# A change to a kernel

A Trainium2 kernel in raw Bass. Each change is traced through the code before it is run; then its result is given, and at the end why.

## The inputs

From the reference program:

~~~python
D_MODEL = 1024
BATCH = 1
SEQ = 512
DEPTH = 1
PLE_DIM = 256
D_FF = 2816
EPS = 1e-6
MLA_HEADS = 8
MLA_Q_RANK = 256
MLA_KV_RANK = 256
MLA_NOPE = 64
MLA_ROPE = 32
MLA_V = 64
ROPE_THETA = 10000.0
Q_BLOCK = 128
ML_HEADS = 4
ML_QK = 64
ML_V = 128
ML_CHUNK = 128
CONV_W = 5
N_DIR = 2
MLA_OUT = MLA_HEADS * MLA_V
ML_OUT = ML_HEADS * ML_V
IN_SPLITS = (MLA_Q_RANK, MLA_KV_RANK, MLA_ROPE, ML_HEADS * ML_QK, ML_HEADS * ML_QK, ML_OUT,
             N_DIR * ML_HEADS, N_DIR * ML_HEADS, ML_OUT, 2 * D_MODEL)
IN_WIDTH = sum(IN_SPLITS)
kernel_name = 'hybrid_mla_mlstm_macaron_encoder'
~~~

The reference program's inputs, by name, type and shape:

~~~text
x: float32 [1, 512, 1024]
p: float32 [1, 1, 512, 256]
positions: int32 [1, 512]
ffn1_pre_norm: float32 [1, 1024]
ffn1_post_norm: float32 [1, 1024]
ffn1_w_gate: float32 [1, 1024, 2816]
ffn1_w_up: float32 [1, 1024, 2816]
ffn1_w_down: float32 [1, 2816, 1024]
mix_pre_norm: float32 [1, 1024]
mix_post_norm: float32 [1, 1024]
w_in: float32 [1, 1024, 4144]
mla_q_norm: float32 [1, 256]
mla_kv_norm: float32 [1, 256]
mla_w_uq: float32 [1, 256, 768]
mla_w_uk: float32 [1, 256, 512]
mla_w_uv: float32 [1, 256, 512]
ml_conv_w: float32 [1, 5, 512]
ml_conv_b: float32 [1, 512]
ml_i_bias: float32 [1, 2, 4]
ml_f_bias: float32 [1, 2, 4]
ml_head_norm: float32 [1, 512]
w_branch_mla: float32 [1, 512, 1024]
w_branch_ml: float32 [1, 512, 1024]
w_out: float32 [1, 1024, 1024]
ffn2_pre_norm: float32 [1, 1024]
ffn2_post_norm: float32 [1, 1024]
ffn2_w_gate: float32 [1, 1024, 2816]
ffn2_w_up: float32 [1, 1024, 2816]
ffn2_w_down: float32 [1, 2816, 1024]
ple_pre_norm: float32 [1, 1024]
ple_post_norm: float32 [1, 1024]
ple_w_proj: float32 [1, 256, 1024]
ple_w_gate: float32 [1, 1024, 1024]
~~~

## The kernel

This version passes the check below. Parts that the changes do not touch are left out, as marked.

~~~python
from contextlib import ExitStack
import numpy as np
import concourse.bass as bass
from concourse import mybir
ALU = mybir.AluOpType
ACT = mybir.ActivationFunctionType
AX = mybir.AxisListType
F32 = mybir.dt.float32
F32R = mybir.dt.float32r
I32 = mybir.dt.int32
P = 128
S = 512
D = 1024
KD = D // P
TB = S // P
F = 2816
KF = F // P
# ... lines 18 to 21 left out
MLH, MLQK, MLV = 4, 64, 128
CONV = 5
# ... lines 24 to 38 left out
CQ = DN1 + KF
SPC = CQ + 4
MQK = SPC + 1
UQ = MQK + 4
# ... lines 43 to 53 stand in the diff
EP = DN2 + KF
PG = EP + 2
# ... lines 56 to 62 stand in the diff
    VEC[_name] = NVEC
    NVEC += _rows
YBANK = [4, 5, 6, 7, 0, 1, 2, 3]
# ... lines 66 to 78 left out
def block_build(nc, w, const, out, ctx):
# ... lines 80 to 88 left out
    v_hi = sb("v_hi", [P, KD, S], F32R)
    v_lo = sb("v_lo", [P, KD, S], F32R)
# ... lines 91 to 94 left out
    ones = sb("ones", [P, P])
# ... lines 96 to 98 left out
    scratch = sb("scratch", [P, 4, S])
# ... lines 100 to 103 left out
    def ar(name, shape, kb, dt=F32):
        return at(name, shape, dt, A0 + int(kb * KB))
# ... lines 106 to 116 left out
    gates_a = ar("gates_a", [P, 8, S], 0)
# ... lines 118 to 130 left out
    oT_hi = ar("oT_hi", [P, 4, S], 16.5, F32R)
    oT_lo = ar("oT_lo", [P, 4, S], 24.5, F32R)
    gates_b = ar("gates_b", [P, 8, S], 32.5)
    V = ar("V", [P, TB, S], 48.5)
    og = ar("og", [P, TB, S], 56.5)
    HS = ar("HS", [P, TB, S], 64.5)
    K_tm = ar("K_tm", [P, TB, 256], 72.5)
# ... lines 138 to 144 stand in the diff
    pT_hi = ar("pT_hi", [P, 2, S], 40, F32R)
    pT_lo = ar("pT_lo", [P, 2, S], 44, F32R)
    o_sb = ar("o_sb", [P, TB, D], 50)
    B = [ctx.enter_context(nc.psum_tensor(f"bank{i}", [P, S], F32)) for i in range(8)]
# ... lines 149 to 156 left out
    rc = scol(4)
# ... lines 158 to 166 left out
    den = scol(8)
    hsq = scol(16)
# ... lines 169 to 172 left out
    D8 = [scol(32), scol(32)]
    def sem(name):
# ... lines 175 to 181 stand in the diff
    ang_ready, cs_ready = sem("ang_ready"), sem("cs_ready")
    out_stored = sem("out_stored")
    class Signals(dict):
# ... lines 185 to 187 left out
        def __missing__(self, name):
            self[name] = sem(f"{self.prefix}_{name}")
            return self[name]
    class Boundary:
# ... lines 192 to 201 left out
        def wait(self, eng, name, value):
            eng.wait_ge(self.signals[name], sum(self.PER[name][:self.n]) + value)
    bs = [Boundary(n) for n in range(5)]
    def three(o, ws, a_hi, a_lo, start, stop):
        whi, wlo = ws
        nc.tensor.matmul(o, whi, a_hi, start=start, stop=False)
        nc.tensor.matmul(o, whi, a_lo, start=False, stop=False)
        return nc.tensor.matmul(o, wlo, a_hi, start=False, stop=stop)
    def three_tm(o, ws, a_hi, a_lo, start, stop):
        whi, wlo = ws
        nc.tensor.matmul(o, a_hi, whi, start=start, stop=False)
        nc.tensor.matmul(o, a_hi, wlo, start=False, stop=False)
        return nc.tensor.matmul(o, a_lo, whi, start=False, stop=stop)
    def wv(n, a, b):
        s = n % RING
        return w_hi[:, s, a:b], w_lo[:, s, a:b]
# ... lines 218 to 233 left out
    def hi_upto(act, n):
        while hi_next[0] <= min(n, CHUNKS - 1):
            split_hi(act, hi_next[0])
            hi_next[0] += 1
    def lo_upto(dve, n):
        while lo_next[0] <= min(n, CHUNKS - 1):
            split_lo(dve, lo_next[0])
            lo_next[0] += 1
    def act_after(act, n):
        hi_upto(act, n + 3)
        act.wait_ge(w_used, n + 1)
    def dve_after(dve, n):
        lo_upto(dve, n + 3)
        dve.wait_ge(w_used, n + 1)
# ... lines 248 to 273 left out
    def col(name, m):
        c = VEC[name] + m
        return cols[:, c:c + 1]
    def bcast_rows(o, c, last_only=True):
        for tb in range(TB):
# ... lines 279 to 282 left out
        for tb in range(TB):
# ... lines 284 to 334 left out
    def v_tiles_act(act, n, pre):
        b = bs[n]
        for m in range(KD):
            b.wait(act, "h_ready", m + 1)
            nc.scalar.activation(v_hi[:, m, :], h[:, m, :], ACT.Copy, scale=pre(m)).then_inc(b["vhi_ready"], 1)
            if m >= 4:
                b.wait(act, "h_acc", m - 3)
            nc.scalar.activation(scratch[:, m % 4, :], h[:, m, :], ACT.Square).then_inc(b["hsq_ready"], 1)
    def h_squares_pool(pool, n):
        b = bs[n]
        for m in range(KD):
            b.wait(pool, "hsq_ready", m + 1)
            if m == 0:
                nc.gpsimd.tensor_copy(sqacc[:], scratch[:, 0, :]).then_inc(b["h_acc"], 1)
            else:
                b.wait(pool, "h_acc", m)
                nc.gpsimd.tensor_tensor(sqacc[:], sqacc[:], scratch[:, m % 4, :], ALU.add).then_inc(b["h_acc"], 1)
    def lead_pe(pe, n, N):
        b = bs[n]
# ... lines 354 to 365 stand in the diff
                b.wait(pe, "h_acc", KD)
                token_sums(B[HSTAT_BANK], sqacc).then_inc(b["h2_ready"], 1)
        b.wait(pe, "r2_ready", 1)
        bcast_rows(B[R2_BANK], rc).then_inc(b["r2b_ready"], 1)
    def lead_dve(dve, n, N):
        b = bs[n]
        lo_upto(dve, N + 4)
        b.wait(dve, "h2_ready", 1)
        rsqrt(dve, rc, B[HSTAT_BANK][:, 0:TB], TB, 1.0 / D).then_inc(b["r2_ready"], 1)
        lo_upto(dve, N + 5)
        b.wait(dve, "r2b_ready", 1)
        nc.vector.tensor_copy(r_b[:], B[R2_BANK][:]).then_inc(b["rb_ready"], 1)
        b.wait(dve, "rb_ready", 1)
    def lead_act(act, n, N):
        hi_upto(act, N + 5)
    def ffn(n, N, DN, wg, wu, wd):
        gate0, silu0 = sem(f"f{n}_gate0"), sem(f"f{n}_silu0")
        gate_scaled, silu_done = sem(f"f{n}_gate_scaled"), sem(f"f{n}_silu_done")
        silu_r, prod_done = sem(f"f{n}_silu_r"), sem(f"f{n}_prod_done")
        phi, prod_ready = sem(f"f{n}_phi"), sem(f"f{n}_prod_ready")
        NI = F // 256
# ... lines 387 to 393 stand in the diff
            for j in range(4):
                if N + j >= RING:
                    sp.wait_ge(w_lo_done, N + j - RING + 1)
                sp_load(sp, 0, j)
            with sp.Fori(1, NI) as i:
                for j in range(4):
                    sp.wait_ge(w_lo_done, 4 * i + (N + j - RING + 1))
                    sp_load(sp, i, j)
            def down(k, j):
                m = DN + j
                sp.wait_ge(w_lo_done, k + (DN - RING + 1))
                sp.dma_start(w_raw[:, m % RING, :], wd[0, bass.ds(k * P, P), :]).then_inc(w_loaded[m % RING], 16)
            with sp.Fori(0, KF // 4) as i:
                for j in range(4):
                    down(4 * i + j, j)
            for j in range(KF // 4 * 4, KF):
# ... lines 410 to 416 stand in the diff
                    if j == 0:
                        pe.wait_ge(gate_scaled, 2 * i)
                    if j == 2:
                        pe.wait_ge(prod_done, 2 * i)
                    for kk in range(4):
                        k = 4 * (j % 2) + kk
# ... lines 423 to 426 left out
                    last.then_inc(w_used, 1)
            def down(k, j, first=False, final=False):
                pe.wait_ge(w_lo_done, k + (DN + 1))
                ph = prod_hi[:, k, :] if isinstance(k, int) else prod_hi[:, bass.ds(k, 1), :].rearrange("p a s -> p (a s)")
                pl = prod_lo[:, k, :] if isinstance(k, int) else prod_lo[:, bass.ds(k, 1), :].rearrange("p a s -> p (a s)")
                for m in range(KD):
                    if first and m == 4:
                        pe.wait_ge(gate_scaled, 2 * NI)
# ... lines 435 to 439 left out
                last.then_inc(w_used, 1)
            pe.wait_ge(prod_ready, 2 * (NI - 1))
            for k in range(4):
                down(k, k, first=(k == 0))
# ... lines 444 to 446 left out
            pe.wait_ge(prod_ready, 2 * NI)
            for k in range(KF // 4 * 4, KF):
# ... lines 449 to 455 stand in the diff
                                        ALU.mult).then_inc(gate0 if first else gate_scaled, 1)
            for f in range(2):
                dve.wait_ge(silu0 if first else silu_done, (f + 1) if first else 2 * i + (f - 1))
                nc.vector.tensor_tensor(scratch[:, f, :], scratch[:, f, :], r_b[:], ALU.mult).then_inc(silu_r, 1)
        def ups_dve(dve, i, first):
            dve.wait_ge(w_used, 4 * i + (N + 4))
            for f in range(2):
# ... lines 463 to 465 left out
                nc.vector.tensor_tensor(scratch[:, 2 + f, :], B[(6 if first else 2) + f][:], scratch[:, f, :],
                                        ALU.mult).then_inc(prod_done, 1)
            for f in range(2):
                dve.wait_ge(phi, 2 * i + (f + 1))
                o = prod_lo[:, 2 * i + f, :] if first else prod_lo[:, bass.ds(2 * i + f, 1), :].rearrange("p a s -> p (a s)")
# ... lines 471 to 482 stand in the diff
                gates_dve(dve, i, False)
                split_lo(dve, N + 6, i)
# ... lines 485 to 490 left out
        def silu_act(act, i, first):
            for f in range(2):
                act.wait_ge(gate0 if first else gate_scaled, (f + 1) if first else 2 * i + (f + 1))
                nc.scalar.activation(scratch[:, f, :], scratch[:, f, :], ACT.Silu).then_inc(silu0 if first else silu_done, 1)
        def phi_act(act, i, first):
            for f in range(2):
                act.wait_ge(prod_done, 2 * i + (f + 1))
                o = prod_hi[:, 2 * i + f, :] if first else prod_hi[:, bass.ds(2 * i + f, 1), :].rearrange("p a s -> p (a s)")
                nc.scalar.activation(o, scratch[:, 2 + f, :], ACT.Copy).then_inc(phi, 1)
# ... lines 500 to 529 left out
    ms = Signals("mix")
    w_in = w["w_in"]
    def sp_chunk(sp, n, pieces):
        if n >= RING:
            sp.wait_ge(w_lo_done, n - RING + 1)
        for dst, src in pieces:
            sp.dma_start(dst, src).then_inc(w_loaded[n % RING], 16)
    def raw(n):
        return w_raw[:, n % RING, :]
    def cols4(sp, n, wt, half, c0):
        sp_chunk(sp, n, [(raw(n).rearrange("p (k c) -> p k c", k=4),
                          wt[0, half * 512:half * 512 + 512, c0:c0 + 256].rearrange("(k p) c -> p k c", p=P))])
    def cols2(sp, n, wt, r0, c0):
        sp_chunk(sp, n, [(raw(n).rearrange("p (k c) -> p k c", k=2),
# ... lines 544 to 550 stand in the diff
                           (r[:, :, 96:112], wk[:, :, C_KR + 16:C_KR + 32]),
                           (r[:, :, 112:128], wk[:, :, C_KR:C_KR + 16]),
                           (r[:, :, 0:8], wk[:, :, C_I:C_I + 8]),
                           (r[:, :, 32:40], wk[:, :, C_F:C_F + 8])])
        for j in range(4):
            cols4(sp, MQK + j, w_in, j % 2, C_MQ + 256 * (j // 2))
        for j in range(2):
# ... lines 558 to 561 left out
            sp.wait_ge(w_lo_done, UQ + j - RING + 1)
# ... lines 563 to 565 left out
            for dst, src in pcs:
                sp.dma_start(dst, src).then_inc(w_loaded[s], 16)
        cols2(sp, UK, w["mla_w_uk"], 0, 0)
        cols2(sp, UV, w["mla_w_uv"], 0, 0)
# ... lines 570 to 582 stand in the diff
            cols4(sp, WO + j, w["w_out"], j % 2, 256 * (j // 2))
    MQB = [1, 2, 3, 4]
# ... lines 585 to 587 left out
    def fm_pair(pe, n, half, banks, a_hi, a_lo, ktiles):
        pe.wait_ge(w_lo_done, n + 1)
        for kk in range(4):
            k = 4 * half + kk
            for f in range(2):
                c = kk * 256 + f * P
                last = three(B[banks[f]][:], wv(n, c, c + P), a_hi[:, k, :], a_lo[:, k, :], k == 0, k == ktiles - 1)
        last.then_inc(w_used, 1)
    def q_padded(hh, c):
        return (mqk if hh % 2 == 0 else tbuf)[:, hh // 2, c * P:(c + 1) * P]
    def mixer_pe(pe):
        lead_pe(pe, 1, CQ)
        pe.wait_ge(w_lo_done, SPC + 1)
# ... lines 601 to 643 left out
        for tb in range(TB):
# ... lines 645 to 664 left out
        for hd in range(HEADS + 1):
# ... lines 666 to 683 left out
            if hd < HEADS:
                if hd % 2 == 0 and hd >= 2:
# ... lines 686 to 691 stand in the diff
            if j >= 2:
                pe.wait_ge(ms["oT_split"], j - 1)
# ... lines 694 to 719 stand in the diff
            for c in range(TB):
                last = nc.tensor.transpose(B[2 + d][:, c * P:(c + 1) * P], scratch[:, d, c * P:(c + 1) * P], ident[:])
            last.then_inc(ms["RQ_T"], 1)
        pe.wait_ge(ms["mqk_done"], 6)
        for pr in range(2):
# ... lines 725 to 735 stand in the diff
        pe.wait_ge(ms["decb"], 4)
        def mb(u):
# ... lines 738 to 753 left out
        for u in range(8):
            d, c = units[u]
# ... lines 756 to 761 stand in the diff
            first, final = u < 2, u >= 6
            pe.wait_ge(ms["Sm"], u + 1)
            if not final:
                pe.wait_ge(ms["Kp"], u + 1)
            if u >= 1:
                pe.wait_ge(ms["den"], u)
# ... lines 768 to 780 left out
            if not final:
                for pr in range(2):
                    last = nc.tensor.matmul(B[6][:, 72 + pr:73 + pr], kp[pr], ones[:, 0:1], start=True, stop=True)
            last.then_inc(ms["num"], 1)
            if not final:
                for pr in range(2):
# ... lines 787 to 792 stand in the diff
                pe.wait_ge(ms["bT_split"], j - 1)
            for tb in range(TB):
                last = nc.tensor.transpose(B[3 + j % 2][:, tb * P:(tb + 1) * P], HS[:, tb, j * P:(j + 1) * P], ident[:])
# ... lines 796 to 812 stand in the diff
        wc = VEC["ml_conv_w"]
        for j in range(CONV):
            sc = cols[:, wc + 4 * j + ct:wc + 4 * j + ct + 1]
            src = conv_in[:, ct, j:j + S]
            if j == 0:
                ins = nc.vector.tensor_scalar(o, src, sc, None, ALU.mult)
# ... lines 819 to 826 left out
    def mixer_dve(dve):
        lead_dve(dve, 1, CQ)
# ... lines 829 to 835 stand in the diff
            dve.wait_ge(ms["cq_hi"], t + 1)
            g = col("mla_q_norm", t) if t < 2 else col("mla_kv_norm", t - 2)
            nc.vector.scalar_tensor_tensor(cq_lo[:, t, :], cq_t[:, t, :], g, cq_hi[:, t, :].bitcast(F32), ALU.mult,
                                           ALU.subtract).then_inc(ms["cq_split"], 1)
        dve_after(dve, SPC)
# ... lines 841 to 885 left out
                nc.vector.tensor_tensor(gates_a[:, 2 * g + f, :], B[f][:], r_b[:], ALU.mult).then_inc(ms["ga"], 1)
        for hd in range(HEADS + 1):
# ... lines 888 to 904 left out
            if hd < HEADS:
                lo_upto(dve, GAC + hd + 3)
                if hd < 4:
                    conv_tile(dve, hd)
        o_out(HEADS - 1)
        for j in range(4):
# ... lines 911 to 922 stand in the diff
                return ap if d == 0 else ap[:, ::-1]
            RQ = scratch[:, d, :]
# ... lines 925 to 942 left out
            nc.vector.tensor_tensor(dcy[d][0:8, :], mc[d][0:8, :], mlast, ALU.subtract).then_inc(ms["dcy"], 1)
            dlink(dve, nc.vector.tensor_tensor(v4(RQ[32:40, :]), mc[d][0:8, :, None].broadcast_to([8, TB, P]), v4(M),
                                               ALU.subtract))
            dlink(dve, nc.vector.scalar_tensor_tensor(RQ[64:72, :], bb, -1.0, M, ALU.mult, ALU.subtract))
            nc.vector.tensor_tensor(v4(RQ[96:104, :]), v4(RQ[0:8, :]),
# ... lines 948 to 954 stand in the diff
                                    ident[0:8, None, 0:8].broadcast_to([8, 4, 8]),
# ... lines 956 to 961 stand in the diff
            if u >= 2:
                dve.wait_ge(ms["num"], u - 1)
            for hh in range(MLH):
                nc.vector.scalar_tensor_tensor(scratch[:, u % 2, hh * P:(hh + 1) * P], B[2][:, hh * P:(hh + 1) * P],
                                               cx[:, d, c, 0, 4 * d + hh:4 * d + hh + 1], maskbig[:, d, :],
                                               ALU.subtract, ALU.max).then_inc(ms["Ebig"], 1)
        def gb_out(g):
            dve_after(dve, GBC + 2 * g + 1)
            for f in range(2):
                nc.vector.tensor_tensor(gates_b[:, 2 * g + f, :], B[f][:], r_b[:], ALU.mult).then_inc(ms["gb"], 1)
# ... lines 972 to 985 stand in the diff
            tmp, dn4 = scratch[:, 2 + u % 2, :], den[:, 4 * (u % 2):4 * (u % 2) + 4]
            inter = cx[:, d, c, 1, 4 * d:4 * d + 4]
            floor = cx[:, d, c, 2, 4 * d:4 * d + 4]
# ... lines 989 to 999 left out
            nc.vector.reciprocal(dn4, dn4).then_inc(ms["den"], 1)
            if u < 6:
                dve.wait_ge(ms["Cps"], u + 1)
                for hh in range(MLH):
                    b0, pr = 64 * (hh % 2), hh // 2
                    src = B[5][b0:b0 + 64, 256 * pr + P * (hh % 2):256 * pr + P * (hh % 2) + P]
                    st = C[b0:b0 + 64, d, pr, :]
                    if u < 2:
                        nc.vector.tensor_copy(st, src).then_inc(ms["Cnew"], 1)
                    else:
                        dc = decb[b0:b0 + 64, 8 * d + 2 * c + pr:8 * d + 2 * c + pr + 1]
                        nc.vector.scalar_tensor_tensor(st, st, dc, src, ALU.mult, ALU.add).then_inc(ms["Cnew"], 1)
                for pr in range(2):
# ... lines 1013 to 1015 left out
                    else:
                        dc = decb[:, 8 * d + 2 * c + pr:8 * d + 2 * c + pr + 1]
# ... lines 1018 to 1024 stand in the diff
        for tb in range(TB):
            for hh in range(MLH):
                o = HS[:, tb, hh * P:(hh + 1) * P]
# ... lines 1028 to 1038 stand in the diff
                                    ALU.subtract).then_inc(ms["mixed"], 1)
        for g in range(4):
            dve_after(dve, BB + g)
# ... lines 1042 to 1048 stand in the diff
                dve.wait_ge(ms["mx_t"], m + 1)
                if m >= 1:
                    mix_lo(m - 1)
        mix_lo(7)
    def mixer_act(act):
        lead_act(act, 1, CQ)
        bs[1].wait(act, "h_acc", KD)
        for t in range(4):
# ... lines 1057 to 1059 left out
            nc.scalar.activation(cq_hi[:, t, :], cq_t[:, t, :], ACT.Copy, scale=g).then_inc(ms["cq_hi"], 1)
            nc.scalar.activation(scratch[:, t, :], cq_t[:, t, :], ACT.Square).then_inc(ms["cq_sq"], 1)
# ... lines 1062 to 1064 left out
        alink(act, nc.scalar.activation(x, x, ACT.Exp, scale=-1.0))
        nc.scalar.activation(x, x, ACT.Ln, bias=1.0).then_inc(ms["f_ln"], 1)
        act_after(act, UV)
        for tb in range(TB):
            nc.scalar.activation(Vm[:, tb, :], B[VB[tb]][:], ACT.Copy, scale=rq[:, 4 + tb:5 + tb]).then_inc(ms["Vm_done"], 1)
        for hd in range(HEADS + 1):
            for b in range(TB):
# ... lines 1072 to 1074 left out
                if hd < HEADS:
                    s = 4 * hd + b
                    act.wait_ge(ms["nb"], s + 1)
                    nc.scalar.activation(Pm[:, b, :], B[2 + s % 3][:], ACT.Exp, bias=nb[:, b:b + 1],
                                         scale=rqs[:, b:b + 1], accum_out=sums[:, s:s + 1]).then_inc(ms["exp"], 1)
                if hd >= 1 and b % 2 == 0:
                    nc.scalar.activation(PT[:, 0, :], B[5][:], ACT.Copy).then_inc(ms["pt_even"], 1)
            if hd < HEADS:
                hi_upto(act, GAC + hd + 3)
        for j in range(4):
            act.wait_ge(ms["oTT"], j + 1)
            nc.scalar.activation(oT_hi[:, j, :], B[5 + j % 2][:], ACT.Copy).then_inc(ms["oT_hi"], 1)
# ... lines 1087 to 1093 stand in the diff
                                 bias=col("ml_conv_b", ct)).then_inc(ms["mqk_done"], 1)
# ... lines 1095 to 1107 stand in the diff
            nc.scalar.activation(cx[:, d, :, 0, :], src[:, :, 0, 0:8], ACT.Copy).then_inc(ms["cx"], 1)
            nc.scalar.activation(cx[:, d, :, 1:4, :], src[:, :, 1:4, 0:8], ACT.Exp).then_inc(ms["cx"], 1)
        for pr in range(2):
            act.wait_ge(ms["kT_T"], pr + 1)
            nc.scalar.activation(K_tm[:, :, pr * P:(pr + 1) * P], v4(B[4 + 3 * pr][:]), ACT.Copy).then_inc(ms["K_tm"], 1)
        act.wait_ge(ms["decb_ps"], 1)
# ... lines 1114 to 1139 stand in the diff
            nc.scalar.activation(v_hi[:, m, :], gates_b[:, m, :], ACT.Copy).then_inc(ms["mixhi"], 1)
    HN_ORDER = [c for _, c in UNITS[4:]]
    def mixer_pool(pool):
# ... lines 1143 to 1154 stand in the diff
            nc.gpsimd.memset(tbuf[0:64, ct, :], 0.0).then_inc(ms["q_split"], 1)
            pool.wait_ge(ms["q_split"], 3 * ct + 2)
            nc.gpsimd.memset(mqk[64:128, ct, :], 0.0).then_inc(ms["q_split"], 1)
            pool.wait_ge(ms["q_split"], 3 * ct + 3)
        pool.wait_ge(ms["cx"], 4)
        pool.wait_ge(ms["K_tm"], 2)
        for u in range(9):
            if u < 6:
# ... lines 1163 to 1165 left out
                nc.gpsimd.tensor_tensor(v4(sqacc[:, 256 * (u % 2):256 * (u % 2) + 256]), v4(K_tm[:, c, :]),
                                        cx[:, d, c, 3, 4 * d:4 * d + 4][:, :, None].broadcast_to([P, MLH, MLQK]),
                                        ALU.mult).then_inc(ms["Kp"], 1)
            if u >= 1:
                x = u - 1
                d, c = UNITS[x]
                pool.wait_ge(ms["den"], x + 1)
# ... lines 1173 to 1175 left out
                    nc.gpsimd.tensor_tensor(v4(HS[:, c, :]), tmp, rd, ALU.mult).then_inc(ms["hs"], 1)
# ... lines 1177 to 1179 left out
                    nc.gpsimd.tensor_tensor(HS[:, c, :], HS[:, c, :], scratch[:, 2 + x % 2, :], ALU.add).then_inc(ms["hs"], 1)
# ... lines 1181 to 1206 left out
    def pT_act(act):
        for k in range(2):
            act.wait_ge(ps["pT"], k + 1)
            nc.scalar.activation(pT_hi[:, k, :], B[EB[k]][:], ACT.Copy).then_inc(ps["pT_hi"], 1)
    def pT_dve(dve):
        for k in range(2):
            dve.wait_ge(ps["pT_hi"], k + 1)
            nc.vector.tensor_tensor(pT_lo[:, k, :], B[EB[k]][:], pT_hi[:, k, :].bitcast(F32),
                                    ALU.subtract).then_inc(ps["pT_split"], 1)
    def e_act(act, i):
        hi_upto(act, EP + i + 3)
        act.wait_ge(w_used, EP + i + 1)
        for q in range(4):
            nc.scalar.activation(e_sb[:, 4 * i + q, :], B[EB[q]][:], ACT.Copy).then_inc(ps["e_out"], 1)
    def gate_pe(pe):
        pe.wait_ge(ps["e_out"], 8)
        lead_pe(pe, 3, PG)
        bs[3].wait(pe, "rb_ready", 1)
        for g in (2, 3):
            for half in range(2):
                fm_pair(pe, PG + 2 * g + half, half, [2 * (g - 2), 2 * (g - 2) + 1], v_hi, v_lo, KD)
# ... lines 1228 to 1234 stand in the diff
            nc.vector.tensor_tensor(ys[:, m, :], ys[:, m, :], e_sb[:, m, :], ALU.mult).then_inc(ps["gy"], 1)
        for m in range(KD):
            scale(m)
# ... lines 1238 to 1293 left out
    def _(sp):
        sp.dma_start(ident[:], const["ident"]).then_inc(consts_in, 16)
        sp.dma_start(x_tm[:], w["x"][0].rearrange("(b p) d -> p b d", p=P)).then_inc(x_in, 16)
        r = 0
        for name, rows in VEC_ROWS:
            src = w[name][0]
            src = src.rearrange("j (m p) -> (j m) p", p=P) if name == "ml_conv_w" else src.rearrange("(m p) -> m p", p=P)
            sp.dma_start(vec_rows[r:r + rows, :], src).then_inc(consts_in, 16)
            r += rows
        sp.dma_start(ifb[0:8, 0:1], w["ml_i_bias"].rearrange("a d h -> (d h) a")).then_inc(consts_in, 16)
# ... lines 1304 to 1310 stand in the diff
        for i in range(2):
            sp.dma_start(p_tm[i][:], w["p"][0, 0, 256 * i:256 * i + 256].rearrange("(b p) d -> p b d", p=P)).then_inc(p_in, 16)
# ... lines 1313 to 1319 stand in the diff
            sp.dma_start(out[0, :, q * 256:(q + 1) * 256].rearrange("(b p) d -> p b d", p=P),
                         o_sb[:, :, q * 256:(q + 1) * 256]).then_inc(out_stored, 16)
        sp.wait_ge(out_stored, 64)
    @block.gpsimd
    def _(pool):
        nc.gpsimd.memset(ones[:], 1.0).then_inc(ones_made, 1)
        h_squares_pool(pool, 0)
        h_squares_pool(pool, 1)
        bs[1].wait(pool, "y_sum", KD)
# ... lines 1329 to 1460 left out
~~~

## The check

Each version is built for the chip and then run in the instruction-level simulator with its race detector on. The run must end, and the outputs must be finite and agree with the reference within bounds. A version can fail by a data race, a semaphore race, a deadlock, NaN or inf, wrong values, a read of memory that it has not written, or a refusal by the build. The simulator fills memory that was never written with NaN and refuses most reads of bytes that still belong to an earlier tile. The race detector takes semaphore waits and drains, with what follows from them, as order. Queue order serves between TensorE's matmuls and transposes, except in the row-tile case below; on another engine it does not order a compute instruction's write after an earlier compute instruction's read, whatever the distance. It also counts as data races, when nothing orders them, two engines on one PSUM bank and 32-partition quadrant, reads included; two matmuls from different row tiles of one tiling mode into one bank and quadrant; and two Pool instructions in which different Q7 cores both read or both write the same 16 partitions, the cores being counted from each operand's start partition. A wait on an engine's compute instruction covers its earlier compute instructions. Most reads of SBUF or PSUM bytes last written under another tensor's name are refused, padding included.

## Change 1, to the kernel above

~~~diff
--- before.py
+++ after.py
@@ -43,11 +43,11 @@
 UK = UQ + 2
 UV = UK + 1
 GAC = UV + 1
-BA = GAC + 8
-MV = BA + 4
+MV = GAC + 8
 MO = MV + 4
 GBC = MO + 4
-BB = GBC + 8
+BA = GBC + 8
+BB = BA + 4
 WO = BB + 4
 UP2 = WO + 8
 DN2 = UP2 + UPN
@@ -56,7 +56,8 @@
 CHUNKS = PG + 8
 VEC_ROWS = [("ffn1_pre_norm", 8), ("ffn1_post_norm", 8), ("mix_pre_norm", 8), ("mix_post_norm", 8),
             ("ffn2_pre_norm", 8), ("ffn2_post_norm", 8), ("ple_pre_norm", 8), ("ple_post_norm", 8),
-            ("mla_q_norm", 2), ("mla_kv_norm", 2), ("ml_conv_b", 4), ("ml_conv_w", 4 * CONV)]
+            ("mla_q_norm", 2), ("mla_kv_norm", 2), ("ml_conv_b", 4), ("ml_conv_w", 4 * CONV),
+            ("ml_head_norm", 4)]
 VEC = {}
 NVEC = 0
 for _name, _rows in VEC_ROWS:
@@ -138,7 +139,9 @@
     C = ar("C", [P, 2, 2, P], 84.5)
     maskbig = ar("maskbig", [P, 2, P], 86.5)
     Mrows = ar("Mrows", [P, S], 88)
-    headnorm = ar("headnorm", [P, S], 94)
+    hn_junk = ar("hn_junk", [P, S], 94)
+    bT_hi = ar("bT_hi", [P, 4, S], 48.5, F32R)
+    bT_lo = ar("bT_lo", [P, 4, S], 76.5, F32R)
     cx = ar("cx", [P, 2, TB, 4, 8], 96)
     e_sb = ar("e_sb", [P, KD, S], 20)
     p_tm = [ar("p_tm0", [P, 2, PLE], 88), ar("p_tm1", [P, 2, PLE], 94)]
@@ -175,7 +178,7 @@
         return ctx.enter_context(nc.semaphore(name))
     w_loaded = [sem(f"w_loaded{s}") for s in range(RING)]
     w_hi_done, w_lo_done, w_used = sem("w_hi_done"), sem("w_lo_done"), sem("w_used")
-    consts_in, x_in, p_in, pos_in, late_in = sem("consts_in"), sem("x_in"), sem("p_in"), sem("pos_in"), sem("late_in")
+    consts_in, x_in, p_in, pos_in = sem("consts_in"), sem("x_in"), sem("p_in"), sem("pos_in")
     masks_made = sem("masks_made")
     pool_step, dve_step, act_step = sem("pool_step"), sem("dve_step"), sem("act_step")
     ones_made, vecs_T, cols_ready = sem("ones_made"), sem("vecs_T"), sem("cols_ready")
@@ -354,12 +357,12 @@
         for j in range(4):
             pe.wait_ge(w_lo_done, N + j + 1)
             for kk in range(4):
-                k = 4 * (j % 2) + kk
-                if j < 2:
+                k = 4 * (j // 2) + kk
+                if j % 2 == 0:
                     b.wait(pe, "v_ready", max(k + 1, 2))
                 for f in range(2):
                     c = kk * 256 + f * P
-                    last = three(B[4 + 2 * (j // 2) + f][:], wv(N + j, c, c + P), v_hi[:, k, :], v_lo[:, k, :],
+                    last = three(B[4 + 2 * (j % 2) + f][:], wv(N + j, c, c + P), v_hi[:, k, :], v_lo[:, k, :],
                                  k == 0, k == KD - 1)
             last.then_inc(w_used, 1)
             if j == 2:
@@ -387,7 +390,8 @@
         yb = bs[n + 1]
         def sp_load(sp, i, j):
             m = N + j
-            src = (wg if j < 2 else wu)[0, (j % 2) * 512:(j % 2) * 512 + 512, bass.ds(i * 256, 256)]
+            up, half = (j // 2, j % 2) if not isinstance(i, int) else (j % 2, j // 2)
+            src = (wu if up else wg)[0, half * 512:half * 512 + 512, bass.ds(i * 256, 256)]
             sp.dma_start(w_raw[:, m % RING, :].rearrange("p (k c) -> p k c", k=4),
                          src.rearrange("(k p) c -> p k c", p=P)).then_inc(w_loaded[m % RING], 16)
         def sp_prog(sp):
@@ -410,7 +414,6 @@
                 down(j, j)
         def pe_prog(pe):
             lead_pe(pe, n, N)
-            bs[n].wait(pe, "rb_ready", 1)
             with pe.Fori(1, NI) as i:
                 for j in range(4):
                     pe.wait_ge(w_lo_done, 4 * i + (N + j + 1))
@@ -449,7 +452,7 @@
                 down(k, k, final=(k == KF - 1))
         def gates_dve(dve, i, first):
             for f in range(2):
-                dve.wait_ge(w_used, 4 * i + (N + 2))
+                dve.wait_ge(w_used, 4 * i + (N + (3 if first else 2)))
                 if not first:
                     dve.wait_ge(prod_ready, 2 * i + f - 1)
                 nc.vector.tensor_tensor(scratch[:, f, :], B[(4 if first else 0) + f][:], r_b[:],
@@ -471,12 +474,12 @@
                 hh = prod_hi[:, 2 * i + f, :] if first else prod_hi[:, bass.ds(2 * i + f, 1), :].rearrange("p a s -> p (a s)")
                 nc.vector.tensor_tensor(o, scratch[:, 2 + f, :], hh.bitcast(F32), ALU.subtract).then_inc(prod_ready, 1)
         def dve_prog(dve):
+            dve.sem_inc(gate_scaled, 2)
             lead_dve(dve, n, N)
             gates_dve(dve, 0, True)
             lo_upto(dve, N + 6)
             ups_dve(dve, 0, True)
             assert lo_next[0] == N + 7
-            dve.sem_inc(gate_scaled, 2)
             with dve.Fori(1, NI) as i:
                 for j in range(3):
                     split_lo(dve, N + 3 + j, i)
@@ -544,7 +547,7 @@
                           wt[0, r0:r0 + 256, c0:c0 + 512].rearrange("(k p) c -> p k c", p=P))])
     def mixer_sp(sp):
         for j in range(4):
-            cols4(sp, CQ + j, w_in, j % 2, 256 * (j // 2))
+            cols4(sp, CQ + j, w_in, j // 2, 256 * (j % 2))
         r = raw(SPC).rearrange("p (k c) -> p k c", k=KD)
         wk = w_in[0].rearrange("(k p) c -> p k c", p=P)
         sp_chunk(sp, SPC, [(r[:, :, 64:96], wk[:, :, C_KR:C_KR + 32]),
@@ -570,13 +573,13 @@
         for j in range(8):
             cols4(sp, GAC + j, w_in, j % 2, C_G + 256 * (j // 2))
         for j in range(4):
-            cols4(sp, BA + j, w["w_branch_mla"], 0, 256 * j)
-        for j in range(4):
             cols2(sp, MV + j, w_in, 256 * j, C_MV)
         for j in range(4):
             cols2(sp, MO + j, w_in, 256 * j, C_MO)
         for j in range(8):
             cols4(sp, GBC + j, w_in, j % 2, C_G + D + 256 * (j // 2))
+        for j in range(4):
+            cols4(sp, BA + j, w["w_branch_mla"], 0, 256 * j)
         for j in range(4):
             cols4(sp, BB + j, w["w_branch_ml"], 0, 256 * j)
         for j in range(8):
@@ -686,6 +689,7 @@
                     pe.wait_ge(ms["ga"], hd)
                 fm_pair(pe, GAC + hd, hd % 2, [0, 1], v_hi, v_lo, KD)
         pv(4 * HEADS - 1)
+        MVB, MOB = [2, 3, 4, 7], [0, 1, 5, 6]
         for j in range(4):
             if j == 0:
                 pe.wait_ge(ms["o_done"], HEADS)
@@ -694,26 +698,21 @@
             for tb in range(TB):
                 last = nc.tensor.transpose(B[5 + j % 2][:, tb * P:(tb + 1) * P], O[:, tb, j * P:(j + 1) * P], ident[:])
             last.then_inc(ms["oTT"], 1)
-        MVB = [2, 3, 4, 7]
+        def tm_chunk(n0, j, banks):
+            pe.wait_ge(w_lo_done, n0 + j + 1)
+            for kk in range(2):
+                k = 2 * j + kk
+                for tb in range(TB):
+                    last = three_tm(B[banks[tb]][:], wv(n0 + j, kk * 512, (kk + 1) * 512),
+                                    v_hi[:, k, tb * P:(tb + 1) * P], v_lo[:, k, tb * P:(tb + 1) * P],
+                                    k == 0, k == KD - 1)
+            last.then_inc(w_used, 1)
+        for j in range(4):
+            tm_chunk(MV, j, MVB)
+        pe.wait_ge(ms["ga"], 8)
         pe.wait_ge(ms["oT_split"], 4)
-        for g in range(4):
-            if g == 0:
-                pe.wait_ge(ms["ga"], 8)
-            if g >= 1:
-                pe.wait_ge(ms["GM"], 2 * g)
-            fm_pair(pe, BA + g, 0, [0, 1], oT_hi, oT_lo, 4)
-        for banks, N in ((MVB, MV), ([0, 1, 5, 6], MO)):
-            if N == MO:
-                pe.wait_ge(ms["GM"], 8)
-            for j in range(4):
-                pe.wait_ge(w_lo_done, N + j + 1)
-                for kk in range(2):
-                    k = 2 * j + kk
-                    for tb in range(TB):
-                        last = three_tm(B[banks[tb]][:], wv(N + j, kk * 512, (kk + 1) * 512),
-                                        v_hi[:, k, tb * P:(tb + 1) * P], v_lo[:, k, tb * P:(tb + 1) * P],
-                                        k == 0, k == KD - 1)
-                last.then_inc(w_used, 1)
+        tm_chunk(MO, 0, MOB)
+        tm_chunk(MO, 1, MOB)
         pe.wait_ge(ms["Vml"], TB)
         for d in range(2):
             pe.wait_ge(ms["rows"], d + 1)
@@ -725,11 +724,14 @@
             for c in range(TB):
                 last = nc.tensor.transpose(B[4 + 3 * pr][:, c * P:(c + 1) * P], mqk[:, 2 + pr, c * P:(c + 1) * P], ident[:])
             last.then_inc(ms["kT_T"], 1)
-        pe.wait_ge(ms["mo"], TB)
+        tm_chunk(MO, 2, MOB)
         for d in range(2):
             pe.wait_ge(ms["D8"], d + 1)
-            last = nc.tensor.matmul(B[6][:, 32 * d:32 * d + 32], ones[0:8, :], D8[d][0:8, :], start=True, stop=True)
+            if d == 0:
+                pe.wait_ge(ms["cx"], 4)
+            last = nc.tensor.matmul(B[3][:, 32 * d:32 * d + 32], ones[0:8, :], D8[d][0:8, :], start=True, stop=True)
         last.then_inc(ms["decb_ps"], 1)
+        tm_chunk(MO, 3, MOB)
         units = UNITS
         pe.wait_ge(ms["cx"], 4)
         pe.wait_ge(ms["K_tm"], 2)
@@ -756,6 +758,8 @@
             if u % 2 == 0:
                 if u >= 2:
                     pe.wait_ge(ms["gb"], u)
+                else:
+                    pe.wait_ge(ms["mo"], TB)
             fm_pair(pe, GBC + u, u % 2, [0, 1], v_hi, v_lo, KD)
             if u < 7:
                 mb(u + 1)
@@ -787,6 +791,13 @@
                     last = nc.tensor.matmul(B[5][:, 256 * pr:256 * pr + 256], kp[pr], V[:, c, 256 * pr:256 * pr + 256],
                                             start=True, stop=True)
                 last.then_inc(ms["Cps"], 1)
+        pe.wait_ge(ms["gb"], 8)
+        for g in range(4):
+            if g == 2:
+                pe.wait_ge(ms["den"], 8)
+            if g == 3:
+                pe.wait_ge(ms["GM"], 2)
+            fm_pair(pe, BA + g, 0, BRB[g], oT_hi, oT_lo, 4)
         pe.wait_ge(ms["hn"], 16)
         for j in range(4):
             if j >= 2:
@@ -796,17 +807,19 @@
             last.then_inc(ms["bTT"], 1)
         pe.wait_ge(ms["bT_split"], 4)
         for g in range(4):
-            if g == 0:
-                pe.wait_ge(ms["gb"], 8)
-            if g >= 1:
-                pe.wait_ge(ms["b_out"], 2 * g)
-            fm_pair(pe, BB + g, 0, [0, 1], oT_hi, oT_lo, 4)
-        pe.wait_ge(ms["b_out"], 8)
+            if g < 3:
+                pe.wait_ge(ms["GM"], 2 * g + 4 if g < 2 else 8)
+            else:
+                pe.wait_ge(ms["b_out"], 2)
+            fm_pair(pe, BB + g, 0, BRB[g + 1], bT_hi, bT_lo, 4)
         for g in range(4):
             for half in range(2):
                 if g == 0:
                     pe.wait_ge(ms["mixed"], 4 * (half + 1))
+                if g == 0 and half == 0:
+                    pe.wait_ge(ms["b_out"], 4)
                 fm_pair(pe, WO + 2 * g + half, half, [YBANK[2 * g], YBANK[2 * g + 1]], v_hi, v_lo, KD)
+    BRB = [(2, 7), (0, 1), (5, 6), (2, 7), (0, 1)]
     UNITS = [(0, 0), (1, 3), (0, 1), (1, 2), (0, 2), (1, 1), (0, 3), (1, 0)]
     def conv_tile(dve, ct):
         o = mqk[:, ct, :]
@@ -829,7 +842,7 @@
         dlink(dve, nc.vector.memset(conv_in[:, :, 0:2], 0.0))
         dlink(dve, nc.vector.memset(conv_in[:, :, S + 2:S + 4], 0.0))
         for t in range(4):
-            dve_after(dve, CQ + 1 + 2 * (t // 2))
+            dve_after(dve, CQ + 2 + t // 2)
             nc.vector.tensor_tensor(cq_t[:, t, :], B[4 + t][:], r_b[:], ALU.mult).then_inc(ms["cq_t"], 1)
         for t in range(4):
             dve.wait_ge(ms["cq_t"], t + 1)
@@ -911,12 +924,6 @@
             dve.wait_ge(ms["oT_hi"], j + 1)
             nc.vector.tensor_tensor(oT_lo[:, j, :], B[5 + j % 2][:], oT_hi[:, j, :].bitcast(F32),
                                     ALU.subtract).then_inc(ms["oT_split"], 1)
-        for g in range(4):
-            dve_after(dve, BA + g)
-            for f in range(2):
-                m = 2 * g + f
-                dve.wait_ge(ms["ga_sig"], m + 1)
-                nc.vector.tensor_tensor(gates_a[:, m, :], B[f][:], gates_a[:, m, :], ALU.mult).then_inc(ms["GM"], 1)
         bb, dd, M = scratch[0:8, 2, :], scratch[0:8, 3, :], sqacc[0:8, :]
         for d in range(2):
             def rv(ap):
@@ -948,7 +955,6 @@
                                     mlast[:, :, None].broadcast_to([8, TB, P]), ALU.subtract).then_inc(ms["rows"], 1)
             dve.wait_ge(ms["rows"], d + 1)
         lo_upto(dve, MO + 3)
-        lo_upto(dve, GBC + 2)
         for d in range(2):
             dve.wait_ge(ms["dexp"], d + 1)
             nc.vector.tensor_tensor(D8[d][0:8, :].rearrange("p (c r) -> p c r", c=4),
@@ -956,6 +962,7 @@
                                     dcy[d][0:8, :, None].broadcast_to([8, 4, 8]), ALU.mult).then_inc(ms["D8"], 1)
         dve.wait_ge(masks_made, 2)
         dve.wait_ge(ms["cx"], 4)
+        lo_upto(dve, GBC + 2)
         def ebig(u):
             d, c = UNITS[u]
             dve.wait_ge(ms["Mb"], u + 1)
@@ -972,14 +979,14 @@
         ebig(0)
         for u in range(8):
             d, c = UNITS[u]
-            if u % 2 == 0 and u >= 2:
-                gb_out(u // 2 - 1)
             dve.wait_ge(ms["Eexp"], u + 1)
             dve.wait_ge(ms["QK"], u + 1)
             nc.vector.tensor_tensor(scratch[:, u % 2, :], scratch[:, u % 2, :], B[7][:], ALU.mult).then_inc(ms["Sm"], 1)
             lo_upto(dve, GBC + u + 3)
             if u < 7:
                 ebig(u + 1)
+            if u % 2 == 1:
+                gb_out(u // 2)
             dve.wait_ge(ms["num"], u + 1)
             if u >= 2:
                 dve.wait_ge(ms["hs"], u - 1)
@@ -1018,7 +1025,13 @@
                         nc.vector.scalar_tensor_tensor(st, st, dc, B[6][:, 72 + pr:73 + pr], ALU.mult,
                                                        ALU.add).then_inc(ms["Cnew"], 1)
                 dve.wait_ge(ms["Cnew"], 6 * (u + 1))
-        gb_out(3)
+        def gate_mla(g):
+            dve_after(dve, BA + g)
+            for f in range(2):
+                m = 2 * g + f
+                dve.wait_ge(ms["ga_sig"], m + 1)
+                nc.vector.tensor_tensor(gates_a[:, m, :], B[BRB[g][f]][:], gates_a[:, m, :], ALU.mult).then_inc(ms["GM"], 1)
+        gate_mla(0)
         dve.wait_ge(ms["hn_sq"], 16)
         dve.wait_ge(ms["og"], TB)
         dlink(dve, rsqrt(dve, hrs, hsq, 16, 1.0 / MLV))
@@ -1028,11 +1041,12 @@
                 last = nc.vector.scalar_tensor_tensor(o, o, hrs[:, 4 * tb + hh:4 * tb + hh + 1],
                                                       og[:, tb, hh * P:(hh + 1) * P], ALU.mult, ALU.mult)
                 last.then_inc(ms["hn"], 1)
-        lo_upto(dve, BB + 2)
+        for g in range(1, 4):
+            gate_mla(g)
         for j in range(4):
             dve.wait_ge(ms["bT_hi"], j + 1)
-            nc.vector.tensor_tensor(oT_lo[:, j, :], B[3 + j % 2][:], oT_hi[:, j, :].bitcast(F32),
-                                    ALU.subtract).then_inc(ms["bT_split"], 1)
+            nc.vector.scalar_tensor_tensor(bT_lo[:, j, :], B[3 + j % 2][:], col("ml_head_norm", j),
+                                           bT_hi[:, j, :].bitcast(F32), ALU.mult, ALU.subtract).then_inc(ms["bT_split"], 1)
         def mix_lo(m):
             dve.wait_ge(ms["mixhi"], m + 1)
             nc.vector.tensor_tensor(v_lo[:, m, :], gates_b[:, m, :], v_hi[:, m, :].bitcast(F32),
@@ -1042,7 +1056,7 @@
             for f in range(2):
                 m = 2 * g + f
                 dve.wait_ge(ms["gb_sig"], m + 1)
-                nc.vector.tensor_tensor(gates_b[:, m, :], B[f][:], gates_b[:, m, :], ALU.mult).then_inc(ms["b_out"], 1)
+                nc.vector.tensor_tensor(gates_b[:, m, :], B[BRB[g + 1][f]][:], gates_b[:, m, :], ALU.mult).then_inc(ms["b_out"], 1)
                 dve.wait_ge(ms["b_out"], m + 1)
                 nc.vector.tensor_tensor(gates_b[:, m, :], gates_a[:, m, :], gates_b[:, m, :],
                                         ALU.add).then_inc(ms["mx_t"], 1)
@@ -1087,7 +1101,7 @@
         for m in range(8):
             act.wait_ge(ms["ga"], m + 1)
             nc.scalar.activation(gates_a[:, m, :], gates_a[:, m, :], ACT.Sigmoid).then_inc(ms["ga_sig"], 1)
-        hi_upto(act, BA + 4)
+        hi_upto(act, MV + 2)
         for ct in range(4):
             act.wait_ge(ms["conv_done"], ct + 1)
             nc.scalar.activation(mqk[:, ct, :], mqk[:, ct, :], ACT.Silu,
@@ -1095,13 +1109,10 @@
         act_after(act, MV + 3)
         for tb in range(TB):
             nc.scalar.activation(V[:, tb, :], B[[2, 3, 4, 7][tb]][:], ACT.Copy, scale=rc[:, tb:tb + 1]).then_inc(ms["Vml"], 1)
-        act_after(act, MO + 3)
-        for tb in range(TB):
-            nc.scalar.activation(og[:, tb, :], B[[0, 1, 5, 6][tb]][:], ACT.Sigmoid,
-                                 scale=rc[:, tb:tb + 1]).then_inc(ms["mo"], 1)
         for d in range(2):
             act.wait_ge(ms["dcy"], d + 1)
             nc.scalar.activation(dcy[d][0:8, :], dcy[d][0:8, :], ACT.Exp).then_inc(ms["dexp"], 1)
+        hi_upto(act, MO + 3)
         for d in range(2):
             act.wait_ge(ms["RQ_T"], d + 1)
             src = B[2 + d][:].rearrange("p (c q r) -> p c q r", c=4, q=4)
@@ -1114,26 +1125,46 @@
         for d in range(2):
             for par in range(2):
                 r = slice(64 * par, 64 * par + 64)
-                src = B[6][r, 32 * d:32 * d + 32].rearrange("p (c r) -> p c r", c=4)[:, :, 4 * d + par:4 * d + par + 3:2]
+                src = B[3][r, 32 * d:32 * d + 32].rearrange("p (c r) -> p c r", c=4)[:, :, 4 * d + par:4 * d + par + 3:2]
                 nc.scalar.activation(decb[r, 8 * d:8 * d + 8].rearrange("p (c r) -> p c r", c=4), src,
                                      ACT.Copy).then_inc(ms["decb"], 1)
+        act_after(act, MO + 3)
+        for tb in range(TB):
+            nc.scalar.activation(og[:, tb, :], B[[0, 1, 5, 6][tb]][:], ACT.Copy,
+                                 scale=rc[:, tb:tb + 1]).then_inc(ms["mo"], 1)
         for u in range(8):
             act.wait_ge(ms["Ebig"], 4 * u + 4)
             nc.scalar.activation(scratch[:, u % 2, :], scratch[:, u % 2, :], ACT.Exp, scale=-1.0).then_inc(ms["Eexp"], 1)
             hi_upto(act, GBC + u + 3)
         hi_upto(act, GBC + 10)
-        for m in range(8):
+        for tb in range(TB):
+            act.wait_ge(ms["mo"], TB)
+            nc.scalar.activation(og[:, tb, :], og[:, tb, :], ACT.Sigmoid).then_inc(ms["og"], 1)
+        def head_squares(i):
+            act.wait_ge(ms["hs"], 5 + i)
+            tb = HN_ORDER[i]
+            if i == 0:
+                act.wait_ge(ms["Kp"], 6)
+            for hh in range(MLH):
+                squares = (K_tm[:, 2 * i + hh // 2, (hh % 2) * P:(hh % 2) * P + P] if i < 2 else
+                           (hn_junk[:] if i == 2 else scratch[:, 3, :])[:, hh * P:(hh + 1) * P])
+                nc.scalar.activation(squares, HS[:, tb, hh * P:(hh + 1) * P], ACT.Square,
+                                     accum_out=hsq[:, 4 * tb + hh:4 * tb + hh + 1]).then_inc(ms["hn_sq"], 1)
+        def gb_sigmoid(m):
             act.wait_ge(ms["gb"], m + 1)
             nc.scalar.activation(gates_b[:, m, :], gates_b[:, m, :], ACT.Sigmoid).then_inc(ms["gb_sig"], 1)
-        for i in range(16):
-            tb, hh = HN_ORDER[i // 4], i % 4
-            act.wait_ge(ms["hs"], 5 + i // 4)
-            nc.scalar.activation(scratch[:, i // 4, hh * P:(hh + 1) * P],
-                                 HS[:, tb, hh * P:(hh + 1) * P], ACT.Square,
-                                 accum_out=hsq[:, 4 * tb + hh:4 * tb + hh + 1]).then_inc(ms["hn_sq"], 1)
+        for i in range(3):
+            head_squares(i)
+        for m in range(4):
+            gb_sigmoid(m)
+        head_squares(3)
+        for m in range(4, 8):
+            gb_sigmoid(m)
+        hi_upto(act, BA + 6)
         for j in range(4):
             act.wait_ge(ms["bTT"], j + 1)
-            nc.scalar.activation(oT_hi[:, j, :], B[3 + j % 2][:], ACT.Copy).then_inc(ms["bT_hi"], 1)
+            nc.scalar.activation(bT_hi[:, j, :], B[3 + j % 2][:], ACT.Copy,
+                                 scale=col("ml_head_norm", j)).then_inc(ms["bT_hi"], 1)
         for m in range(8):
             hi_upto(act, BB + 3 + m // 2)
             act.wait_ge(ms["mx_t"], m + 1)
@@ -1143,12 +1174,8 @@
         for ct in (2, 3):
             pool.wait_ge(ms["mqk_done"], 4)
             nc.gpsimd.tensor_scalar(mqk[:, ct, :], mqk[:, ct, :], float(MLQK ** -0.5), None, ALU.mult).then_inc(ms["mqk_done"], 1)
-        pool.wait_ge(late_in, 16)
-        for tb in range(TB):
-            pool.wait_ge(ms["mo"], tb + 1)
-            nc.gpsimd.tensor_tensor(og[:, tb, :], og[:, tb, :], headnorm[:], ALU.mult).then_inc(ms["og"], 1)
         pool.wait_ge(ms["rows"], 2)
-        pool.wait_ge(ms["og"], TB)
+        pool.wait_ge(ms["mqk_done"], 6)
         for ct in range(2):
             nc.gpsimd.tensor_copy(tbuf[64:128, ct, :], mqk[64:128, ct, :]).then_inc(ms["q_split"], 1)
             pool.wait_ge(ms["q_split"], 3 * ct + 1)
@@ -1228,7 +1255,7 @@
     def gate_dve(dve):
         lead_dve(dve, 3, PG)
         def scale(m):
-            dve_after(dve, PG + 2 * (m // 2) + 1)
+            dve_after(dve, PG + (2 + m // 2 if m < 4 else 2 * (m // 2) + 1))
             nc.vector.tensor_tensor(ys[:, m, :], B[YBANK[m]][:], r_b[:], ALU.mult).then_inc(ps["g_scaled"], 1)
         def times_e(m):
             dve.wait_ge(ps["g_sig"], m + 1)
@@ -1304,7 +1331,6 @@
         sp.dma_start(ifb[0:8, 1:2], w["ml_f_bias"].rearrange("a d h -> (d h) a")).then_inc(consts_in, 16)
         sp.dma_start(trig[:], const["trig"]).then_inc(pos_in, 16)
         sp.dma_start(pos_i[:], w["positions"].broadcast_to([P, S])).then_inc(pos_in, 16)
-        sp.dma_start(headnorm[:], w["ml_head_norm"].broadcast_to([P, S])).then_inc(late_in, 16)
         f1[0](sp)
         mixer_sp(sp)
         f2[0](sp)
@@ -1313,7 +1339,8 @@
         for j in range(2):
             cols2(sp, EP + j, w["ple_w_proj"], 0, 512 * j)
         for j in range(8):
-            cols4(sp, PG + j, w["ple_w_gate"], j % 2, 256 * (j // 2))
+            half, g = (j // 2, j % 2) if j < 4 else (j % 2, j // 2)
+            cols4(sp, PG + j, w["ple_w_gate"], half, 256 * g)
         for q in range(4):
             sp.wait_ge(ps["o_out"], q + 1)
             sp.wait_ge(o_act, q + 1)
~~~

### Trace

1. Hunks in order.
- Chunk map: BA moves behind GBC. `ml_head_norm` adds 4 rows (NVEC 92 to 96). `headnorm` becomes `hn_junk`; new `bT_hi` at 48.5, `bT_lo` at 76.5. `late_in` goes.
- `lead_pe`: chunk order becomes half-major, banks 4,5 / 6,7 alternating. `sp_load`, CQ and PG loads follow.
- ffn: the PE `rb_ready` wait goes, `gates_dve` first waits N+3, `sem_inc(gate_scaled, 2)` moves to the front.
- Mixer PE: MV starts before the `oT_split` 4 wait; MO is split around the transposes; decay matmuls move from B[6] to B[3]; the `mo` wait moves to u=0; BA runs after the units; BRB banks for BA and BB.
- DVE: `gate_mla` late, `gb_out` at odd u, bT split with the column scale.
- ACT: og copy, later Sigmoid; squares into K_tm, `hn_junk`, scratch 3.
- Pool: the og product goes; it waits `mqk_done` 6.

2. Do lead weights meet the right columns? j=0..3 uses halves 0,0,1,1 and banks (4,5),(6,7),(4,5),(6,7). `sp_load` with integer i has up=j%2, half=j//2; CQ and PG loads use the same map. Finish counts: N+3 for banks 4,5 and N+4 for 6,7. `gates_dve` waits N+3, `dve_after(dve, CQ + 2 + t // 2)` waits CQ+3 and CQ+4, and `scale(m)` waits PG+3 and PG+4. In the Fori, i is not an int, so the old order holds, as PE expects. Values agree.

3. Are banks 6,7 free at j=1? j=0 waited `v_ready` 4, and YBANK puts tiles 2,3 in banks 6,7. The boundary's own bank use is left out.

4. `gate_scaled`: 2 up front, then 2 per trip. PE at i=1 waits 2, at i=2 waits 4, at the end 2*NI=22; trip 10 brings it to 22. ACT at i=1 waits 3 and 4. First gates use `gate0`. The counts hold, but the wait of 2 now orders nothing behind the r_b copy. Can PE overwrite B[R2_BANK] while DVE copies it? Trip i=1, j=0 needs `w_lo_done` N+5, given before that copy, and writes B[0],B[1]. j=2 needs `prod_done` 2, after the copy. So banks 2 and 3 are protected; 0 and 1 are not. Banks 4 to 7 are accumulating during the broadcast. HSTAT_BANK is closed by `r2_ready`. The number of R2_BANK is in lines left out, so this remains a risk without a printed fault.

5. Head norm rows: `[0]` of the weight gives 512 values, 4 rows of 128, and `col("ml_head_norm", j)` belongs to head j, which is transposed tile j. NVEC 96 fits 128 partitions. The wait on `consts_in` is left out; whether it follows VEC_ROWS is not visible.

6. MV into banks 2,3,4,7 without `oT_split` 4: PE has waited `o_done` HEADS, and all PV results depend on exp and on the PT copies. The oT tiles sit in 5,6. MO into 0,1,5,6 follows `ga` 8 and `oT_split` 4. RQ and kT transposes follow `Vml` TB.

7. Decay in B[3]: PE waits `cx` 4, ACT's four reads of B[2],B[3]. ACT reads B[3] after `decb_ps`; PE waits `decb` 4 before the units. MO 3 writes other banks. Closed.

8. Splits around there, with a ring of 4 implied by the unrolled loops. ACT does hi up to MO+2, waits w_used MV+4, copies V, does both `dexp`, then hi MO+3. DVE finishes `rows`, then lo MO+3, D8, `cx` 4, then lo GBC+2. hi of GBC+2 comes after the `decb_ps` wait, which needs D8 and MO 2, both earlier on DVE and PE. No cycle. Lines 925 to 942 are left out.

9. Units. At u=0 PE waits `mo` 4 before banks 0,1 are written; the printed writes of 5,6 in the units come later. DVE u=1: Sm 2, lo GBC+4, Ebig for u=2 (needs Mb 3, num 1), then `gb_out(0)` needs w_used GBC+2, reached before mb(2). PE u=2 waits `gb` 2. u=7: `gb_out(3)` needs GBC+8, issued before PE's wait on Sm 8. No cycle.

10. BA banks. g=0 (2,7): Sm 8 was waited, covering Ebig. g=1 (0,1): `gb` 8. g=2 (5,6): `den` 8 covers the last Cnew and the u=7 reads. g=3 (2,7): `GM` 2. BB: g=0 (0,1) `GM` 4; g=1 (5,6) `GM` 6; g=2 (2,7) `GM` 8; g=3 (0,1) `b_out` 2. WO g=0 on 4,5: `bT_split` 4, `b_out` 4; g=1 on 6,7 follows `mixed` 8, hence all b_out. Every reuse has its reader's count.

11. Splits at the tail. DVE has lo through GBC+10=BA+2; `gate_mla(0)` wants lo BA+3, whose hi comes only at `hi_upto(act, BA + 6)`, after squares and sigmoids. Those need `hs` 8 and `gb` 8, both given before `gate_mla(0)` through den 8 and gb_out(3). hi BA+6 needs w_used BA+3: PE g=0..2 need lo BA+2 and den 8, present. Its raw load needs w_lo_done BA+3, present. Then lo BA+6=BB+2 serves BB 0..2; BB+3 comes in the first BB trip with ACT at m=0. It runs through.

12. Buffers. K_tm squares: i=0 takes blocks 0,1 and i=1 blocks 2,3, after `Kp` 6, Pool's last K_tm read. `hn_junk` is only written, on the 2 KiB formerly holding the norm. Scratch 3 is written after `hs` 8, Pool's last use. bT_hi covers V exactly (48.5 to 56.5); bTT comes from PE after its last V read. bT_lo lies 76.5 to 84.5, between K_tm and C; its neighbour there is left out, but PE's use precedes bTT, and all four tiles are written before BB. oT must survive until BA; the printed allocations leave 16.5 to 32.5 alone.

13. Same-engine reads: the mix sum reads gates_a written by DVE itself; w_used BB+g+1 follows PE's `GM` waits, so it is ordered. og: copy, `mo` TB wait, Sigmoid, `og` TB before the product. Pool's q copy keeps `rows` 2 and gains `mqk_done` 6. The bT operation takes PSUM and SBUF inputs with a column scalar, legal on VectorE.

14. Weighing: no printed line yields a fault. The riskiest access is the PE write of B[0],B[1] in ffn trip 1 against the r_b copy; j=2 closes banks 2,3 by `prod_done`, and only R2_BANK of 0 or 1 would race. Next come unseen boundary uses of banks 6,7. Within the mixer the riskiest is BA g=2, closed by `pe.wait_ge(ms["den"], 8)`. The forecast is a pass, with a PSUM race as the main alternative.

Verdict before the run: it passes the check (chance of passing: 72 in 100).

### Result

The version passed the check.

## Why change 1 passed

A near version deadlocked:

~~~text
DeadlockException: Deadlock detected!
simulate(): machine quiescent with 23 timeline(s) still parked — deadlock:
  core 0 I-1502: parked on SemWait { wait: SyncWait { sync_type: semaphore, id: 104, ant_name: Some("w_hi_done"), wait_mode: sem_ge_imm, wait_value: Some(96), wait_reg: None }, receive_overhead_ns: 7 }
  core 0 I-2870: parked on SemWait { wait: SyncWait { sync_type: semaphore, id: 223, ant_name: Some("mix_decb_ps"), wait_mode: sem_ge_imm, wait_value: Some(1), wait_reg: None }, receive_overhead_ns: 8 }
[cut]
~~~

From that version to this one:

~~~diff
--- before.py
+++ after.py
@@ -956,5 +956,4 @@
             dve.wait_ge(ms["rows"], d + 1)
         lo_upto(dve, MO + 3)
-        lo_upto(dve, GBC + 2)
         for d in range(2):
             dve.wait_ge(ms["dexp"], d + 1)
@@ -964,4 +963,5 @@
         dve.wait_ge(masks_made, 2)
         dve.wait_ge(ms["cx"], 4)
+        lo_upto(dve, GBC + 2)
         def ebig(u):
             d, c = UNITS[u]
~~~

The split chain around the decay matmuls could most easily have broken. ACT's `hi_upto(act, MO + 3)` stops just below GBC. Its next high splits come from `act_after(act, MO + 3)`, which reaches MO+6 = GBC+2 but stands behind `act.wait_ge(ms["decb_ps"], 1)`. PE gives `decb_ps` only after `pe.wait_ge(ms["D8"], d + 1)`, and DVE makes D8. DVE must therefore ask for no low split past MO+3 before D8. Here it does not: `lo_upto(dve, GBC + 2)` follows D8 and `dve.wait_ge(ms["cx"], 4)`.

The near version had that call before the D8 loop. DVE then waited for ACT's high split of chunk GBC, ACT for `decb_ps`, PE for D8, and D8 stood behind DVE's wait. The message shows two sides: a wait for `w_hi_done` at 96 and one for `mix_decb_ps` at 1. The instructions' engines are not printed; DVE and ACT are likely. Taking ffn1's first part as 4 * 11 = 44 chunks from chunk 0, GBC is chunk 95, whose split needs count 96.

The deciding rule comes from the code: each engine's waits stand in its program order, and DVE may not ask for a high split that ACT makes only after DVE's own later product.

On a chip. No chip run of this version is shown, and a pass in the simulator leaves that open.

The trace in hindsight. The forecast was right. Step 8 decided it: "lo MO+3, D8, cx 4, then lo GBC+2", with the high split of GBC+2 after the `decb_ps` wait. That is the cycle the near run closed. Two side remarks are false, though neither changes the forecast. Step 12 says that the printed allocations leave 16.5 to 32.5 alone, but `e_sb = ar("e_sb", [P, KD, S], 20)` covers 20 to 36; its printed writes are in `e_act`, on the chunks `EP` after the mixer. Step 4 says that banks 4 to 7 are accumulating during the broadcast, but `bcast_rows` stands after the loop over j, so they hold finished sums that DVE has not yet read. Step 4 left open whether R2_BANK is 0 or 1, and step 3 left the boundary's use of banks 6 and 7. Both rested on left-out lines, and the pass settles them for the race detector only. Step 5's placing of the `consts_in` wait and step 12's unseen neighbour of `bT_lo` were also open and showed no fault. The ring of 4 in step 8 was inferred from unrolled loops.

To carry over. When a look-ahead of shared weight splits is moved across a handshake, list for each split the wait that stands before it on the producing engine, and check that the consuming engine has already issued what that wait needs.
